# A change to a kernel

A Trainium2 kernel in raw Bass. Each change is traced through the code before it is run; then its result is given, and at the end why.

## The inputs

From the reference program:

~~~python
D_MODEL = 1024
BATCH = 1
SEQ = 1024
DEPTH = 1
NSA_HEADS = 8
NSA_KV_GROUPS = 2
NSA_HEAD_DIM = 64
NSA_WIDTH = NSA_HEADS * NSA_HEAD_DIM
NSA_KV_DIM = NSA_KV_GROUPS * NSA_HEAD_DIM
CMP_LEN = 32
CMP_STRIDE = 16
CMP_HIDDEN = 64
SEL_BLOCK = 64
SEL_TOPK = 16
WINDOW = 512
Q_BLOCK = 128
FORCE_BONUS = 1.0e4
MLSTM_HEADS = 4
MLSTM_HEAD_DIM = 128
MLSTM_WIDTH = MLSTM_HEADS * MLSTM_HEAD_DIM
MLSTM_CONV = 4
MLSTM_CHUNK = 64
IN_SIZES = (NSA_WIDTH, NSA_KV_DIM, NSA_KV_DIM, NSA_KV_DIM, NSA_KV_DIM, NSA_KV_DIM, NSA_KV_DIM, NSA_HEADS * 3,
            MLSTM_WIDTH, MLSTM_WIDTH, MLSTM_WIDTH, MLSTM_WIDTH, MLSTM_HEADS, MLSTM_HEADS)
D_IN = 3360
MIX_WIDTH = NSA_WIDTH + MLSTM_WIDTH
MEM_LEN = 256
MEM_HEADS = 4
MEM_HEAD_DIM = D_MODEL // MEM_HEADS
D_FF = 2816
FFN_CONV = 3
EPS = 1e-6
kernel_name = 'hymba_nsa_mlstm_convffn_block'
~~~

The reference program's inputs, by name, type and shape:

~~~text
x: float32 [1, 1024, 1024]
mem: float32 [1, 256, 1024]
g_mix: float32 [1, 1024]
w_in: float32 [1, 1024, 3360]
cmp_pos_k: float32 [1, 32, 64]
cmp_w1_k: float32 [1, 2048, 64]
cmp_w2_k: float32 [1, 64, 64]
cmp_pos_v: float32 [1, 32, 64]
cmp_w1_v: float32 [1, 2048, 64]
cmp_w2_v: float32 [1, 64, 64]
mlstm_conv_w: float32 [1, 4, 1024]
mlstm_b_i: float32 [1, 4]
mlstm_b_f: float32 [1, 4]
g_head_nsa: float32 [1, 512]
g_head_mlstm: float32 [1, 512]
w_out: float32 [1, 1024, 1024]
g_mem_q: float32 [1, 1024]
g_mem_kv: float32 [1, 1024]
w_mem_q: float32 [1, 1024, 1024]
w_mem_k: float32 [1, 1024, 1024]
w_mem_v: float32 [1, 1024, 1024]
w_mem_o: float32 [1, 1024, 1024]
g_ffn: float32 [1, 1024]
w_up: float32 [1, 1024, 5632]
ffn_conv_w: float32 [1, 3, 5632]
w_down: float32 [1, 2816, 1024]
g_final: float32 [1024]
~~~

## The kernel

This version passes the check below. Parts that the changes do not touch are left out, as marked.

~~~python
from contextlib import ExitStack, contextmanager
import concourse.bass as bass
from concourse import mybir
FP32 = mybir.dt.float32
FP32R = mybir.dt.float32r
ACT = mybir.ActivationFunctionType
ALU = mybir.AluOpType
AX = mybir.AxisListType
P = 128
D = 1024
SEQ = 1024
KT = D // P
TT = SEQ // P
HALF = 512
NH, G, DH = 8, 2, 64
CMP_LEN, CMP_STRIDE, CMP_HID = 32, 16, 64
NCMP = (SEQ - CMP_LEN) // CMP_STRIDE + 1
WT = 512 // P
MH, MDH, TAPS = 4, 128, 4
MEMT = 256 // P
# ... lines 21 to 25 left out
EPS = 1e-6
# ... lines 27 to 38 left out
GH = NH // G
P_COLS = 66 * P
T_LAG = 2560
FIRST_BANK = 2
# ... lines 43 to 49 left out
    _, _, br, _, n = part_of(s)
# ... lines 51 to 57 left out
        _, _, br, _, n = part_of(s)
# ... lines 59 to 64 left out
    for _, job in due:
        steps.append(("o", job, 0))
    return steps
STEPS = key_steps()
# ... lines 69 to 72 left out
    at, free, spans, top = [], [], [], 0
# ... lines 74 to 81 left out
        free.append(max(old, default=0))
# ... lines 83 to 86 left out
    order, done, scored, turned = [], 0, 0, 0
# ... lines 88 to 130 left out
    up, down = w["w_up"][0], w["w_down"][0]
# ... lines 132 to 156 left out
    def __init__(self, sem, step=1):
        self.sem, self.step, self.n, self.loops = sem, step, 0, []
    def add(self, k=1):
        self.n += k
    def value(self, behind=0):
        v = (self.n - behind) * self.step
        assert v > 0
        for i, per in self.loops:
            v = i * (per * self.step) + v
        return v
    def past(self, k):
        return bool(self.loops) or self.n > k
    def next(self):
        self.n += 1
        return self.value()
    def up(self, k=1):
        self.n += k
        return self.step * k
# ... lines 175 to 177 left out
    def resize(self, size):
        self.size, self.start = size, self.chunks.n
    def bank(self):
        return (self.chunks.n - self.start) % self.size
@contextmanager
def engine_loop(eng, turns, per_turn):
    with eng.Fori(0, turns) as i:
        began = {t: t.n for t, _ in per_turn}
        for t, per in per_turn:
            t.loops.append((i, per))
        yield i
        off = [(t.sem, t.n - began[t], per) for t, per in per_turn if t.n - began[t] != per]
        assert not off, off
        for t, per in per_turn:
            t.loops.pop()
            t.n = began[t] + per * turns
def build(nc, x_rows, mem, w_tiles, params, cmp_first, cmp_second, gate_bias, final_gain, out):
    ctx = ExitStack()
    with ctx:
        KB = 1024
        BASE = 16 * KB + 128
        END = 229344
        def at(name, offset, shape, dt=FP32):
            size = 4
            for s in shape[1:]:
                size *= s
            assert BASE + offset + size <= END, (name, BASE + offset + size - END)
            return nc.alloc_sbuf_tensor_at(name, shape, dt, offset=BASE + offset)
# ... lines 206 to 213 left out
        h_hi = keep("h_hi", [P, KT, SEQ], FP32R)
        h_lo = keep("h_lo", [P, KT, SEQ], FP32R)
        w_raw = [keep(f"w_raw{s}", [P, KT * P]) for s in range(2)]
        w_hi = [keep(f"w_hi{s}", [P, KT * P], FP32R) for s in range(2)]
        w_lo_at = cursor[0]
        w_lo = [keep(f"w_lo{s}", [P, KT * P], FP32R) for s in range(2)]
        ident = keep("ident", [P, P])
        ones = keep("ones", [P, 1])
        N_GAIN, N_CM, N_POS, N_CF = 6 * KT, TAPS * 2 * MH, 2 * CMP_STRIDE, FTAPS * 2 * FT
        par = keep("par", [P, N_GAIN + N_CM + N_POS + N_CF])
        gains = par[:, 0:N_GAIN].rearrange("p (n k) -> p n k", k=KT)
        G_MIX, G_HEAD, G_MQ, G_MKV, G_FFN, G_FIN = range(6)
        conv_m = par[:, N_GAIN:N_GAIN + N_CM].rearrange("p (t k) -> p t k", t=TAPS)
# ... lines 227 to 230 left out
        log_in = keep("log_in", [P, TT, MH])
        den_floor = keep("den_floor", [P, TT, MH])
        ssq = keep("ssq", [P, TT, NH + MH])
        rstd = keep("rstd", [P, TT, NH + MH])
# ... lines 235 to 239 left out
        mmask = keep("mmask", [P, P])
        ident_r = keep("ident_r", [P, P], FP32R)
        col_r = keep("col_r", [P, 2, TT], FP32R)
        FREE = cursor[0]
# ... lines 244 to 249 left out
        r_in = at("r_in", FREE + 72 * KB, [P, SEQ])
# ... lines 251 to 257 left out
        o_nsa = at("o_nsa", FREE + 56 * KB, [P, TT, NH * DH])
# ... lines 259 to 287 left out
        q_dram = nc.dram_tensor("q_dram", (2, NH, DH, SEQ), FP32)
        o_gate = at("o_gate", FREE, [P, MH, SEQ])
        u_raw = at("u_raw", FREE + 16 * KB, [P, 4 + SEQ])
        c = FREE + 20 * KB + 32
        u_conv = at("u_conv", c, [P, SEQ])
        mq_hi = at("mq_hi", c + 4 * KB, [P, SEQ], FP32R)
        mq_lo = at("mq_lo", c + 8 * KB, [P, SEQ], FP32R)
        mk_hi = at("mk_hi", c + 12 * KB, [P, SEQ], FP32R)
        mk_lo = at("mk_lo", c + 16 * KB, [P, SEQ], FP32R)
        mv_feat = at("mv_feat", c + 20 * KB, [P, SEQ])
# ... lines 298 to 306 stand in the diff
        acc = at("acc", FREE, [P, SEQ])
        r_bc = at("r_bc", FREE + 4 * KB, [P, SEQ])
        x_t = at("x_t", FREE + 16 * KB, [P, KT, SEQ])
        hm_hi = at("hm_hi", FREE + 48 * KB, [P, KT, MEM], FP32R)
        hm_lo = at("hm_lo", FREE + 56 * KB, [P, KT, MEM], FP32R)
        mem_tok = at("mem_tok", FREE + 64 * KB, [P, MEMT, D])
# ... lines 313 to 316 left out
        xq = at("xq", FREE + 96 * KB, [P, 2, SEQ])
# ... lines 318 to 324 stand in the diff
        w_raw += [at(f"w_raw{s}", FREE + (104 + 4 * (s - 2)) * KB, [P, KT * P]) for s in (2, 3)]
# ... lines 326 to 340 left out
        def moved(name):
# ... lines 342 to 346 left out
            ks, cs = {"b11": (lo_k, left), "b21": (hi_k, left), "b22": (hi_k, right), "t3": (lo_k, right)}[name]
# ... lines 348 to 359 left out
        ps = ctx.enter_context(nc.psum_tensor("ps", [P, 8, HALF], FP32))
        ps_flat = ps[:, :, :].rearrange("p b n -> p (b n)")
        names = {}
        for name in ("chunk_done chunk_freed tile_started weights_split w_loaded0 w_loaded1 w_hi_made pool_chain "
                     "masks_ready vector_chain hi_ready std_ready junk_written gains_loaded bias_loaded w1_loaded "
# ... lines 365 to 372 stand in the diff
                     "sum_made op_high op_ready z_stored0 z_stored1 z_loaded0 z_loaded1 z_loaded2 z_loaded3 z_high z_split z_used "
# ... lines 374 to 615 left out
        def _(pe):
# ... lines 617 to 623 stand in the diff
            r_col_ready, qk_ready, split_ready = t("r_col_ready"), t("qk_ready"), t("split_ready")
            sums_ready, spread_ready = t("sums_ready"), t("spread_ready")
            sq_used, tile_started, weights_split = t("sq_used"), t("tile_started"), t("weights_split")
# ... lines 627 to 630 left out
            ring = Ring(chunk_done)
            def open_chunk():
                if chunk_done.n >= ring.size:
                    pe.wait_ge(chunk_freed.sem, chunk_done.value(ring.size - 1))
                return ring.bank()
            def freed_now():
                pe.wait_ge(chunk_freed.sem, chunk_done.value())
            def product(out_ap, slot_k, x_hi, x_lo, first, last, tag=None):
                whi, wlo = slot_k
                ins = mm(out_ap, whi, x_hi, start=first, stop=False)
                if tag:
                    ins.then_inc(tile_started.sem, tile_started.up())
                mm(out_ap, whi, x_lo, start=False, stop=False)
                return mm(out_ap, wlo, x_hi, start=False, stop=last)
            def next_weights():
                pe.wait_ge(weights_split.sem, weights_split.next())
                return (weights_split.n - 1) % 2
            def each_piece(c, k):
                pe.wait_ge(h_ready.sem, h_ready.next())
            def gemm_tile(x_hi, x_lo, width=SEQ, wait_piece=None, skip=0, after_half=None):
                s = next_weights()
                for c in range(0, width, HALF):
                    if c and after_half:
                        after_half()
                    n = min(HALF, width - c)
                    b = open_chunk()
                    for k in range(KT):
                        if wait_piece:
                            wait_piece(c // HALF, k)
                        w = (w_hi[s][:, k * P:k * P + P], w_lo[s][:, k * P:k * P + P])
                        last = product(ps[:, b, 0:n], w, x_hi[:, k, c:c + n], x_lo[:, k, c:c + n],
                                       k == 0, k == KT - 1, tag=(c == 0 and k == 0))
                    last.then_inc(chunk_done.sem, chunk_done.up(1 + (skip if c + HALF >= width else 0)))
            def gemm_loop(turns, tiles, x_hi, x_lo, width=SEQ):
                per = tiles * ((width + HALF - 1) // HALF)
                assert per % 4 == 0
                with engine_loop(pe, turns, [(weights_split, tiles), (tile_started, tiles), (chunk_done, per)]):
                    for _ in range(tiles):
                        gemm_tile(x_hi, x_lo, width)
            def transposes(parts):
                b = open_chunk()
                for src, n, at_col in parts:
                    m = src.shape[-1]
                    last = transpose(ps[0:m, b, at_col:at_col + n], src, ident[0:n, 0:n])
                last.then_inc(chunk_done.sem, chunk_done.up())
# ... lines 676 to 818 left out
            for what, z in NSA_ORDER:
                if what == "s":
                    score_head(z)
                else:
                    kind, s, _ = STEPS[z]
# ... lines 824 to 830 left out
                        summed += 1
# ... lines 832 to 840 stand in the diff
                    transposes([(mv_feat[:, (4 * q + j) * P:(4 * q + j + 1) * P], P, j * P) for j in range(4)])
                pe.wait_ge(qk_ready.sem, qk_ready.next())
                for j, a, e in pieces:
                    b = open_chunk()
# ... lines 845 to 878 stand in the diff
            gemm_loop(KT // 4, 4, hm_hi, hm_lo, MEM)
            freed_now()
# ... lines 881 to 885 left out
            freed_now()
            with engine_loop(pe, XH, [(weights_split, 2), (tile_started, 2), (chunk_done, 20), (xv_ready, 1)]) as hd:
# ... lines 888 to 1026 left out
        def _(act):
            t = View()
            chunk_done, chunk_freed, conv_done = t("chunk_done"), t("chunk_freed"), t("conv_done")
# ... lines 1030 to 1036 stand in the diff
            block_low, q_stored = t("block_low"), [t("q_stored0", 16), t("q_stored1", 16)]
            silu_done, sq_ready, sq_used = t("silu_done"), t("sq_ready"), t("sq_used")
            ssq_ready, std_ready = t("ssq_ready"), t("std_ready")
            x_exp_ready, x_shift_ready = t("x_exp_ready"), t("x_shift_ready")
            z_made, col_ready, tap_ready = t("z_made"), t("col_ready"), t("tap_ready")
            kv_hi_made, tile_started, y_t_ready = t("kv_hi_made"), t("tile_started"), t("y_t_ready")
            w_loaded0, w_loaded1 = t("w_loaded0", 16), t("w_loaded1", 16)
            mem_loaded = t("mem_loaded", 16)
            q_split = t("q_split")
            xh_loaded = t("xh_loaded", 16)
            f = act.activation
            ring = Ring(chunk_done)
            def chunk():
                b = ring.bank()
                act.wait_ge(chunk_done.sem, chunk_done.next())
                return b
            def freed_now():
                act.wait_ge(chunk_freed.sem, chunk_done.value())
# ... lines 1055 to 1136 left out
            act.wait_ge(t("m_negated").sem, t("m_negated").next())
# ... lines 1138 to 1173 left out
            for what, z in NSA_ORDER:
# ... lines 1175 to 1179 left out
                kind, s, _ = STEPS[z]
# ... lines 1181 to 1190 left out
            act.wait_ge(ssq_ready.sem, ssq_ready.next())
# ... lines 1192 to 1208 stand in the diff
                    chunk_done.add(1)
                    a2 = a + P if a == P * j else a
# ... lines 1211 to 1259 stand in the diff
                    f(h_hi[:, k, cs], src[:, k, cs], ACT.Copy,
                      scale=1.0 if gain is None else gains[:, gain, k:k + 1]).then_inc(hi_ready.sem, hi_ready.up())
            act.wait_ge(mem_loaded.sem, mem_loaded.value())
            for i in range(MEMT):
                f(sq[0][:, :], mem_tok[:, i, :], ACT.Square, accum_out=ssq[:, i, 0:1]).then_inc(
                    junk_written.sem, junk_written.up())
                act.wait_ge(junk_written.sem, junk_written.value())
# ... lines 1267 to 1281 stand in the diff
            tile_started.add(FIRST_KV)
            for n in range(2 * KT):
                slot = (FIRST_KV + n) % 2
                act.wait_ge(w_loaded[slot].sem, w_loaded[slot].next())
                act.wait_ge(tile_started.sem, tile_started.value())
                f(w_hi[slot][:, :], w_raw[slot][:, :], ACT.Copy).then_inc(kv_hi_made.sem, kv_hi_made.up())
                tile_started.add(1)
# ... lines 1289 to 1419 left out
            for i in range(TT):
                act.wait_ge(y_t_ready.sem, y_t_ready.next())
                f(sq[i % 2][:, :], ps_flat[:, 2 * (i % 4) * HALF:2 * (i % 4) * HALF + D], ACT.Square,
                  accum_out=ssq[:, i, 0:1]).then_inc(junk_written.sem, junk_written.up())
                act.wait_ge(junk_written.sem, junk_written.value())
                f(rstd[:, i, 0:1], ssq[:, i, 0:1], ACT.Sqrt, scale=1.0 / D, bias=EPS).then_inc(
                    std_ready.sem, std_ready.up())
        @block.vector
        def _(dve):
            t = View()
            chunk_done, chunk_freed, conv_done = t("chunk_done"), t("chunk_freed"), t("conv_done")
# ... lines 1431 to 1439 stand in the diff
            r_col_ready, split_ready = t("r_col_ready"), t("split_ready")
            sq_ready, sq_used, ssq_ready = t("sq_ready"), t("sq_used"), t("ssq_ready")
            std_ready, col_ready, sums_ready = t("std_ready"), t("col_ready"), t("sums_ready")
# ... lines 1443 to 1447 left out
            tt, ts, stt = dve.tensor_tensor, dve.tensor_scalar, dve.scalar_tensor_tensor
            ring = Ring(chunk_done)
            def chunk(k=1):
                assert chunk_freed.n == chunk_done.n
                b = ring.bank()
                chunk_done.add(k)
                dve.wait_ge(chunk_done.sem, chunk_done.value())
                return b
            def both(b):
                assert b % 2 == 0
                return ps_flat[:, b * HALF:b * HALF + SEQ]
            def wait_hi():
                dve.wait_ge(hi_ready.sem, hi_ready.next())
            def low(out_lo, src, hi, gain=None):
                if gain is None:
                    return tt(out_lo, src, hi.bitcast(FP32), ALU.subtract)
                return stt(out_lo, src, gain, hi.bitcast(FP32), ALU.mult, ALU.subtract)
# ... lines 1465 to 1468 left out
            def add_square(u, total=acc, squares=sq):
                dve.wait_ge(sq_ready.sem, sq_ready.next())
                dve.wait_ge(sq_used.sem, sq_used.value())
                tt(total[:, :], total[:, :], squares[u][:, :], ALU.add).then_inc(sq_used.sem, sq_used.up())
# ... lines 1473 to 1585 left out
            ts(m_rows[:, :], m_rows[:, :], -1.0, None, ALU.mult).then_inc(t("m_negated").sem, t("m_negated").up())
# ... lines 1587 to 1675 left out
            tt(nsa_sq, nsa_v, nsa_v, ALU.mult).then_inc(vector_chain.sem, vector_chain.up())
            dve.wait_ge(vector_chain.sem, vector_chain.value())
            dve.tensor_reduce(ssq[:, :, 0:NH], nsa_sq.rearrange("p (t h d) -> p t h d", h=NH, d=DH),
                              AX.X, ALU.add).then_inc(ssq_ready.sem, ssq_ready.up())
            std_ready.add(1)
            dve.wait_ge(std_ready.sem, std_ready.value())
            dve.reciprocal(rstd[:, :, 0:NH], rstd[:, :, 0:NH]).then_inc(vector_chain.sem, vector_chain.up())
            dve.wait_ge(vector_chain.sem, vector_chain.value())
            for i in range(TT):
                tt(o_nsa[:, i, :].rearrange("p (h d) -> p h d", d=DH),
                   o_nsa[:, i, :].rearrange("p (h d) -> p h d", d=DH),
# ... lines 1687 to 1726 stand in the diff
                tt(mv_feat[:, :], both(b), r_in[:, :], ALU.mult).then_inc(chunk_freed.sem, chunk_freed.up(4))
                chunk_done.add(2)
                dve.wait_ge(m_loaded.sem, m_loaded.next())
# ... lines 1730 to 1741 stand in the diff
                                         ps[:, b, :].rearrange("p (t d) -> p t d", d=P)).then_inc(
                                             chunk_freed.sem, chunk_freed.up())
                decay_ready.add(1)
                for n, (j, a, e) in enumerate(pieces):
                    b = chunk()
                    a2 = a + P if a == P * j else a
                    first = tri_at(j, a // P)
                    if a2 < e:
                        decay_ready.add(1)
                    dve.wait_ge(decay_ready.sem, decay_ready.value())
                    if a2 > a:
                        ins = tt(tri[:, first, :], ps[:, b, 0:P], u_conv[:, j * P:j * P + P], ALU.mult)
                        if a2 < e:
                            ins.then_inc(vector_chain.sem, vector_chain.up())
                    if a2 < e:
                        at_blk = first + (a2 - a) // P
# ... lines 1758 to 1825 stand in the diff
                    for u in range(2):
                        b = chunk(2)
                        dst = x_flat[:, bass.ds(dve.snap(i * (2 * SEQ) + (KT - 2 * turns + u) * SEQ), SEQ)]
                        tt(dst, both(b), dst, ALU.add).then_inc(chunk_freed.sem, chunk_freed.up(2))
                    for u in range(2):
                        add_square(u)
                dve.wait_ge(chunk_freed.sem, chunk_freed.value())
            def split_low(src, n0, n1, gain=None):
                for n in range(n0, n1):
                    k, cs = n % KT, slice(n // KT * HALF, n // KT * HALF + HALF)
                    wait_hi()
                    low(h_lo[:, k, cs], src[:, k, cs], h_hi[:, k, cs],
                        None if gain is None else gains[:, gain, k:k + 1]).then_inc(h_ready.sem, h_ready.up())
            dve.wait_ge(std_ready.sem, std_ready.next())
            dve.reciprocal(rstd[:, 0:MEMT, 0:1], rstd[:, 0:MEMT, 0:1]).then_inc(vector_chain.sem, vector_chain.up())
            dve.wait_ge(vector_chain.sem, vector_chain.value())
            for i in range(MEMT):
                ins = ts(mem_tok[:, i, :], mem_tok[:, i, :], rstd[:, i, 0:1], None, ALU.mult)
                if i < MEMT - 1:
# ... lines 1845 to 1864 stand in the diff
                slot = (FIRST_KV + kv_hi_made.n - 1) % 2
                low(w_lo[slot][:, :], w_raw[slot][:, :], w_hi[slot][:, :]).then_inc(
                    t("weights_split").sem, t("weights_split").up())
            def take_kv(n):
                b = chunk()
# ... lines 1870 to 1890 left out
            with engine_loop(dve, XH, [(chunk_done, 20), (chunk_freed, 20), (x_shift_ready, TT), (x_exp_ready, TT), (vector_chain, TT),
# ... lines 1892 to 1909 left out
                for what, i in X_ORDER:
# ... lines 1911 to 1918 left out
                    else:
# ... lines 1920 to 1925 left out
                        else:
                            at_x = dve.snap(hd * (2 * SEQ) + (i % 2 * SEQ + i // 2 * HALF))
                            ins = dve.tensor_copy(x_flat[:, bass.ds(at_x, HALF)], ps[:, b, :])
# ... lines 1929 to 1932 left out
            residual_loop()
            columns_start(4)
# ... lines 1935 to 1943 stand in the diff
            def bank(p, q):
                return ps[:, 4 * (p % 2) + q, :]
            def second_sum(p):
                if PLAIN <= p < FT:
                    dve.wait_ge(t("p1_taken").sem, p - PLAIN + 1)
                    after_product(p, 3)
                    tt(u_sum[:, :], p1_sum[:, :], bank(p, 3), ALU.add).then_inc(u_made.sem, u_made.up())
# ... lines 1951 to 1953 left out
            def scaled(p, i):
                b = (4 * (p % 2) + 2 * i) * HALF
                tt(ps_flat[:, b:b + SEQ], ps_flat[:, b:b + SEQ], r_bc[:, :], ALU.mult).then_inc(up_ready.sem, up_ready.up())
# ... lines 1957 to 2059 left out
_INS = ["x_rows", "mem", "w_tiles", "params", "cmp_first", "cmp_second", "gate_bias", "final_gain"]
def kernel(**inputs):
# ... lines 2062 to 2073 left out
    for name in _INS:
        a = np.ascontiguousarray(inputs[name])
        arrays[f"in_{name}"] = a
        args.append(nc.dram_tensor(f"in_{name}", a.shape, mybir.dt.from_np(a.dtype), kind="ExternalInput").ap())
    args.append(nc.dram_tensor("out_y", (1, SEQ, D), FP32, kind="ExternalOutput").ap())
# ... lines 2079 to 2081 left out
~~~

## The check

Each version is built for the chip and then run in the instruction-level simulator with its race detector on. The run must end, and the outputs must be finite and agree with the reference within bounds. A version can fail by a data race, a semaphore race, a deadlock, NaN or inf, wrong values, a read of memory that it has not written, or a refusal by the build. The simulator fills memory that was never written with NaN and refuses most reads of bytes that still belong to an earlier tile. The race detector takes semaphore waits and drains, with what follows from them, as order. Queue order serves between TensorE's matmuls and transposes, except in the row-tile case below; on another engine it does not order a compute instruction's write after an earlier compute instruction's read, whatever the distance. It also counts as data races, when nothing orders them, two engines on one PSUM bank and 32-partition quadrant, reads included; two matmuls from different row tiles of one tiling mode into one bank and quadrant; and two Pool instructions in which different Q7 cores both read or both write the same 16 partitions, the cores being counted from each operand's start partition. A wait on an engine's compute instruction covers its earlier compute instructions. Most reads of SBUF or PSUM bytes last written under another tensor's name are refused, padding included.

## Change 1, to the kernel above

~~~diff
--- before.py
+++ after.py
@@ -298,9 +298,7 @@
         m_bc = at("m_bc", c + 24 * KB, [P, SEQ])
         decay = [at(f"decay{b}", c + (28 + 2 * b) * KB, [P, HALF]) for b in range(2)]
         m_dram = nc.dram_tensor("m_dram", (MH, SEQ), FP32)
-        head_a = at("head_a", c + 32 * KB + 512, [P, 2, TT])
         head_d = at("head_d", c + 32 * KB + 576, [P, 4, TT])
-        head_w = at("head_w", c + 32 * KB + 704, [P, 2, TAPS])
         h_mls = at("h_mls", FREE + 76 * KB, [P, TT, MH * MDH])
         mv_tok = at("mv_tok", FREE + 92 * KB, [P, TT, MDH + 4])
         tri = at("tri", FREE + 96 * KB + 128, [P, TT * (TT + 1) // 2, P])
@@ -318,7 +316,6 @@
         xp_t = at("xp_t", FREE + 104 * KB, [P, MEMT, SEQ])
         xv_h = at("xv_h", FREE + 112 * KB, [P, MEMT, XDH])
         xp = [at(f"xp{b}", FREE + (8 + b) * KB, [P, MEM]) for b in range(4)]
-        gated = [at(f"gated{b}", FREE + (48 + 2 * b) * KB, [P, HALF]) for b in range(4)]
         sq = [at(f"sq{b}", FREE + (8 + 4 * b) * KB, [P, SEQ]) for b in range(2)]
         x_dram = nc.dram_tensor("x_dram", (KT, P, SEQ), FP32)
         z_dram = nc.dram_tensor("z_dram", (FT, P, SEQ), FP32)
@@ -365,8 +362,8 @@
                      "wf_loaded0 wf_loaded1 wf_hi_made wf_split x_split kvp_ready q_split keys_ready "
                      "hid_ready khi_ready gates_ready f_abs_ready ln_step floor_ready log_rows_ready "
                      "q_stored0 q_stored1 q_loaded0 q_loaded1 head_scored head_shifted head_exped sums_inverted probs_scaled "
-                     "block_turned block_high block_low block_summed out_copied conv_ready silu_done qk_ready m_negated m_stored m_loaded diag_ready decay_ready hm_ready hm_taken "
-                     "xh_loaded gate_done ssq_ready mixed_ready split_ready mem_loaded mem_scaled sq_ready sq_used "
+                     "block_turned block_high block_low block_summed out_copied conv_ready silu_done qk_ready m_negated m_stored m_loaded diag_ready decay_ready hm_ready "
+                     "xh_loaded gate_done ssq_ready split_ready mem_loaded mem_scaled sq_ready sq_used "
                      "r_col_ready sums_ready col_ready spread_ready kv_hi_made tap_ready h_ready x_shift_ready "
                      "x_exp_ready xv_ready conv_done gelu_ready "
                      "z_made y_t_ready w_loaded2 w_loaded3 x_saved xg_made t_made t_split prod_done p1_taken p5_taken u_made pair_summed up_ready "
@@ -617,7 +614,7 @@
             t = View()
             chunk_done, chunk_freed, h_ready = t("chunk_done"), t("chunk_freed"), t("h_ready")
             hid_ready, log_rows_ready, masks_ready = t("hid_ready"), t("log_rows_ready"), t("masks_ready")
-            mem_scaled, mixed_ready = t("mem_scaled"), t("mixed_ready")
+            mem_scaled, hm_ready = t("mem_scaled"), t("hm_ready")
             head_scored, head_exped, probs_scaled = t("head_scored"), t("head_exped"), t("probs_scaled")
             block_turned, block_low, block_summed = t("block_turned"), t("block_low"), t("block_summed")
             q_loaded, out_copied = [t("q_loaded0", 16), t("q_loaded1", 16)], t("out_copied")
@@ -832,9 +829,16 @@
             block_low.n = len(STEPS)
             pe.wait_ge(block_low.sem, block_low.value())
             ring.resize(8)
-            with engine_loop(pe, MH, [(weights_split, 4), (tile_started, 4), (chunk_done, 32), (qk_ready, 1)]):
-                for z in range(3):
-                    gemm_tile(h_hi, h_lo, skip=2 if z == 2 else 0)
+            def turn_head(h):
+                pe.wait_ge(hm_ready.sem, h + 1)
+                for q in range(2):
+                    transposes([(h_mls[:, 4 * q + j, h * P:h * P + P], P, j * P) for j in range(4)])
+            for h in range(MH):
+                gemm_tile(h_hi, h_lo)
+                if h:
+                    turn_head(h - 1)
+                gemm_tile(h_hi, h_lo)
+                gemm_tile(h_hi, h_lo, skip=2)
                 gemm_tile(h_hi, h_lo)
                 pe.wait_ge(chunk_freed.sem, chunk_done.value(4))
                 for q in range(2):
@@ -845,34 +849,51 @@
                     product(ps[:, b, 0:e - a], (mk_hi[:, j * P:j * P + P], mk_lo[:, j * P:j * P + P]),
                                      mq_hi[:, a:e], mq_lo[:, a:e], True, True).then_inc(
                                          chunk_done.sem, chunk_done.up())
+                turned = 0
+                if h == MH - 1:
+                    for k in range(4):
+                        for q in range(2):
+                            transposes([(o_nsa[:, 4 * q + j, k * P:k * P + P], P, j * P) for j in range(4)])
+                    turned = 8
                 for i in range(TT):
                     later = len(pieces) - 1 - pieces.index((i, P * i, min(P * i + HALF, SEQ)))
-                    pe.wait_ge(chunk_freed.sem, chunk_done.value(later + i))
+                    pe.wait_ge(chunk_freed.sem, chunk_done.value(later + turned + i))
                     b = open_chunk()
                     for j in range(i + 1):
                         last = mm(ps[:, b, 0:MDH + 1], tri[:, tri_at(j, i), :], mv_tok[:, j, 0:MDH + 1],
                                   start=j == 0, stop=j == i)
                     last.then_inc(chunk_done.sem, chunk_done.up())
-            freed_now()
-            ring.resize(4)
-            for f in range(KT):
-                if f == 4:
-                    pe.wait_ge(mixed_ready.sem, mixed_ready.next())
-                src = o_nsa if f < 4 else h_mls
-                for q in range(2):
-                    transposes([(src[:, 4 * q + j, (f % 4) * P:(f % 4) * P + P], P, j * P) for j in range(4)])
-            def mixed_piece(c, k):
-                if k == 0 and c == 0:
-                    pe.wait_ge(chunk_freed.sem, chunk_done.value(8))
-                if k >= 4:
-                    pe.wait_ge(split_ready.sem, 2 * (k - 4) + c + 1)
-            gemm_tile(h_hi, h_lo, wait_piece=mixed_piece)
-            gemm_tile(h_hi, h_lo)
-            gemm_loop(KT // 2 - 1, 2, h_hi, h_lo)
+            first_two, banks = [], []
+            for n in range(4):
+                pe.wait_ge(chunk_freed.sem, chunk_done.value(5 - n))
+                banks.append((ring.bank() + 2 + n) % 8)
+            def mixed(z, c, k0, k1):
+                for k in range(k0, k1):
+                    if k >= 4:
+                        pe.wait_ge(split_ready.sem, k - 3)
+                    w = (w_hi[first_two[z]][:, k * P:k * P + P], w_lo[first_two[z]][:, k * P:k * P + P])
+                    ins = product(ps[:, banks[2 * z + c], :], w, h_hi[:, k, c * HALF:c * HALF + HALF],
+                                  h_lo[:, k, c * HALF:c * HALF + HALF], k == 0, k == KT - 1, tag=(c == 0 and k == (0, KT - 1)[z]))
+                return ins
+            pe.wait_ge(chunk_freed.sem, chunk_done.value(8))
+            for z in range(2):
+                first_two.append(next_weights())
+                for c in range(2):
+                    mixed(z, c, 0, 4)
+                for c in range(2):
+                    mixed(z, c, 4, KT - 1)
+                    if z == 1 and c == 0:
+                        turn_head(MH - 1)
+            for z in range(2):
+                for c in range(2):
+                    mixed(z, c, KT - 1, KT).then_inc(chunk_done.sem, chunk_done.up())
+            for _ in range(KT - 2):
+                gemm_tile(h_hi, h_lo)
             pe.wait_ge(mem_scaled.sem, mem_scaled.next())
             for k in range(KT):
                 transposes([(mem_tok[:, j, k * P:k * P + P], P, j * P) for j in range(MEMT)])
             freed_now()
+            ring.resize(4)
             token_sums(acc, 4)
             gemm_loop(KT // 4, 4, hm_hi, hm_lo, MEM)
             spread_roots()
@@ -1030,7 +1051,7 @@
             conv_ready, decay_ready, diag_ready = t("conv_ready"), t("decay_ready"), t("diag_ready")
             f_abs_ready, floor_ready, gate_done = t("f_abs_ready"), t("floor_ready"), t("gate_done")
             gates_ready, gelu_ready, hi_ready = t("gates_ready"), t("gelu_ready"), t("hi_ready")
-            hid_ready, hm_ready, hm_taken = t("hid_ready"), t("hm_ready"), t("hm_taken")
+            hid_ready, hm_ready, split_ready = t("hid_ready"), t("hm_ready"), t("split_ready")
             junk_written, khi_ready, ln_step = t("junk_written"), t("khi_ready"), t("ln_step")
             head_shifted, head_exped, out_copied = t("head_shifted"), t("head_exped"), t("out_copied")
             block_turned, block_high, block_summed = t("block_turned"), t("block_high"), t("block_summed")
@@ -1192,17 +1213,15 @@
             f(rstd[:, :, 0:NH], ssq[:, :, 0:NH], ACT.Sqrt, scale=1.0 / DH, bias=EPS).then_inc(
                 std_ready.sem, std_ready.up())
             ring.resize(8)
-            with engine_loop(act, MH, [(chunk_done, 32), (conv_ready, 2), (hi_ready, 2), (silu_done, 2),
-                                       (diag_ready, 1), (decay_ready, 12), (hm_ready, 1),
-                                       (hm_taken, 1), (gate_done, 1), (m_loaded, 1)]) as h:
-                act.dma_start(m_bc[:, :], m_dram[bass.ds(h, 1), :].to_broadcast([P, SEQ])).then_inc(
+            for h in range(MH):
+                act.dma_start(m_bc[:, :], m_dram[h:h + 1, :].to_broadcast([P, SEQ])).then_inc(
                     m_loaded.sem, m_loaded.up())
                 for hi, scale in ((mq_hi, MDH ** -0.5), (mk_hi, 1.0)):
                     act.wait_ge(conv_ready.sem, conv_ready.next())
                     f(u_conv[:, :], u_conv[:, :], ACT.Silu).then_inc(silu_done.sem, silu_done.up())
                     act.wait_ge(silu_done.sem, silu_done.value())
                     f(hi[:, :], u_conv[:, :], ACT.Copy, scale=scale).then_inc(hi_ready.sem, hi_ready.up())
-                chunk_done.add(8 + 2 + 2)
+                chunk_done.add(8 + 2 + 2 + (2 if h else 0))
                 act.wait_ge(diag_ready.sem, diag_ready.next())
                 f(u_conv[:, :], u_conv[:, :], ACT.Exp).then_inc(decay_ready.sem, decay_ready.up())
                 for n, (j, a, e) in enumerate(pieces):
@@ -1211,49 +1230,40 @@
                     if a2 < e:
                         if n >= 2:
                             act.wait_ge(chunk_freed.sem, chunk_done.value(2))
-                        f(decay[n % 2][:, 0:e - a2], m_bc[:, a2:e], ACT.Exp, bias=head_a[:, 0, j:j + 1]).then_inc(
+                        f(decay[n % 2][:, 0:e - a2], m_bc[:, a2:e], ACT.Exp, bias=log_in[:, j, h:h + 1]).then_inc(
                             decay_ready.sem, decay_ready.up())
-                f(o_gate[:, bass.ds(h, 1), :], o_gate[:, bass.ds(h, 1), :], ACT.Sigmoid).then_inc(
-                    gate_done.sem, gate_done.up())
+                f(o_gate[:, h, :], o_gate[:, h, :], ACT.Sigmoid).then_inc(gate_done.sem, gate_done.up())
+                if h == MH - 1:
+                    for k in range(4):
+                        for c in range(2):
+                            b = chunk()
+                            if k == c == 0:
+                                act.wait_ge(decay_ready.sem, decay_ready.value())
+                                act.dma_start(x_t[:, 3:KT, :], x_rows[3:KT, :, :].rearrange("k p s -> p k s")).then_inc(
+                                    xh_loaded.sem, xh_loaded.up())
+                            f(h_hi[:, k, c * HALF:c * HALF + HALF], ps[:, b, :], ACT.Copy,
+                              scale=gains[:, G_HEAD, k:k + 1]).then_inc(hi_ready.sem, hi_ready.up())
+                    act.wait_ge(chunk_freed.sem, chunk_done.value(8))
+                    for k in range(MH - 1):
+                        f(h_hi[:, 4 + k, :], o_gate[:, k, :], ACT.Copy).then_inc(hi_ready.sem, hi_ready.up())
+                    act.dma_start(mem_tok[:, :, :], mem[0, :, :].rearrange("(t p) d -> p t d", p=P)).then_inc(
+                        mem_loaded.sem, mem_loaded.up())
                 chunk_done.add(8)
-                act.wait_ge(hm_ready.sem, hm_ready.next())
-                f(h_mls[:, :, bass.ds(act.snap(h * MDH), MDH)],
-                                    u_conv[:, :].rearrange("p (t d) -> p t d", d=MDH), ACT.Copy).then_inc(
-                                        hm_taken.sem, hm_taken.up())
-            ring.resize(4)
-            ssq_ready.add(MH)
-            act.wait_ge(ssq_ready.sem, ssq_ready.value())
-            hm_taken.add(1)
-            act.wait_ge(hm_taken.sem, hm_taken.value())
-            act.dma_start(x_t[:, :, :], x_rows.rearrange("k p s -> p k s")).then_inc(xh_loaded.sem, xh_loaded.up())
-            f(rstd[:, :, NH:NH + MH], ssq[:, :, NH:NH + MH], ACT.Sqrt, scale=1.0 / MDH, bias=EPS).then_inc(
-                std_ready.sem, std_ready.up())
-            for k in range(4):
-                for c in range(2):
-                    b = chunk()
-                    f(h_hi[:, k, c * HALF:c * HALF + HALF], ps[:, b, :], ACT.Copy,
-                                   scale=gains[:, G_HEAD, k:k + 1]).then_inc(hi_ready.sem, hi_ready.up())
-            for k in range(4, 8):
-                for c in range(2):
-                    chunk_done.add(1)
-                    freed_now()
-                    f(h_hi[:, k, c * HALF:c * HALF + HALF], gated[2 * (k % 2) + c][:, :], ACT.Copy).then_inc(
-                        hi_ready.sem, hi_ready.up())
-            act.wait_ge(chunk_done.sem, chunk_done.value())
-            act.dma_start(mem_tok[:, :, :], mem[0, :, :].rearrange("(t p) d -> p t d", p=P)).then_inc(
-                mem_loaded.sem, mem_loaded.up())
+                act.wait_ge(ssq_ready.sem, ssq_ready.next())
+                f(head_d[:, 3, :], head_d[:, 2, :], ACT.Sqrt, scale=1.0 / MDH, bias=EPS).then_inc(
+                    std_ready.sem, std_ready.up())
+            act.wait_ge(hm_ready.sem, MH)
+            act.dma_start(x_t[:, 0:3, :], x_rows[0:3, :, :].rearrange("k p s -> p k s")).then_inc(
+                xh_loaded.sem, xh_loaded.up())
+            chunk_done.add(2)
+            freed_now()
+            f(h_hi[:, KT - 1, :], o_gate[:, MH - 1, :], ACT.Copy).then_inc(hi_ready.sem, hi_ready.up())
+            act.wait_ge(split_ready.sem, MH)
             def square(u, src):
                 freed_now()
                 act.wait_ge(sq_used.sem, sq_used.value(1))
                 f(sq[u][:, :], src, ACT.Square).then_inc(sq_ready.sem, sq_ready.up())
                 sq_used.add(1)
-            def square_loop(turns=KT // 2):
-                x_flat = x_t[:, :, :].rearrange("p k s -> p (k s)")
-                with engine_loop(act, turns, [(chunk_done, 4), (sq_ready, 2), (sq_used, 2)]) as i:
-                    for u in range(2):
-                        chunk_done.add(2)
-                        at_tile = act.snap(i * (2 * SEQ) + (KT - 2 * turns + u) * SEQ)
-                        square(u, x_flat[:, bass.ds(at_tile, SEQ)])
             def split_hi(src, n0, n1, gain=None):
                 for n in range(n0, n1):
                     k, cs = n % KT, slice(n // KT * HALF, n // KT * HALF + HALF)
@@ -1267,15 +1277,14 @@
             f(rstd[:, 0:MEMT, 0:1], ssq[:, 0:MEMT, 0:1], ACT.Sqrt, scale=1.0 / D, bias=EPS).then_inc(
                 std_ready.sem, std_ready.up())
             sq_used.add(2)
-            chunk_done.add(2)
-            square(0, x_t[:, 0, :])
-            chunk_done.add(2)
-            square(1, x_t[:, 1, :])
-            square_loop(KT // 2 - 1)
+            for k in range(KT):
+                chunk_done.add(2)
+                square(k % 2, x_t[:, k, :])
             for k in range(KT):
                 b = chunk()
                 f(hm_hi[:, k, :], ps[:, b, 0:MEM], ACT.Copy, scale=gains[:, G_MKV, k:k + 1]).then_inc(
                     hi_ready.sem, hi_ready.up())
+            ring.resize(4)
             w_loaded = [w_loaded0, w_loaded1]
             w_loaded0.add((FIRST_KV + 1) // 2)
             w_loaded1.add(FIRST_KV // 2)
@@ -1431,9 +1440,9 @@
             conv_ready, decay_ready, diag_ready = t("conv_ready"), t("decay_ready"), t("diag_ready")
             f_abs_ready, gate_done, gates_ready = t("f_abs_ready"), t("gate_done"), t("gates_ready")
             gelu_ready, h_ready, hi_ready = t("gelu_ready"), t("h_ready"), t("hi_ready")
-            hm_ready, hm_taken, khi_ready = t("hm_ready"), t("hm_taken"), t("khi_ready")
+            hm_ready, khi_ready = t("hm_ready"), t("khi_ready")
             ln_step, log_rows_ready, mem_scaled = t("ln_step"), t("log_rows_ready"), t("mem_scaled")
-            mixed_ready, qk_ready, m_loaded = t("mixed_ready"), t("qk_ready"), t("m_loaded", 16)
+            qk_ready, m_loaded = t("qk_ready"), t("m_loaded", 16)
             head_scored, head_shifted, head_exped = t("head_scored"), t("head_shifted"), t("head_exped")
             sums_inverted, probs_scaled = t("sums_inverted"), t("probs_scaled")
             block_high, block_low = t("block_high"), t("block_low")
@@ -1687,40 +1696,41 @@
                    rstd[:, i, 0:NH, None].to_broadcast([P, NH, DH]), ALU.mult).then_inc(
                        vector_chain.sem, vector_chain.up())
             dve.memset(u_raw[:, 0:4], 0.0).then_inc(vector_chain.sem, vector_chain.up())
-            dve.memset(mv_tok[:, :, MDH:MDH + 1], 1.0).then_inc(hm_taken.sem, hm_taken.up())
-            CH_C = 38
+            dve.memset(mv_tok[:, :, MDH:MDH + 1], 1.0).then_inc(vector_chain.sem, vector_chain.up())
             ring.resize(8)
-            with engine_loop(dve, MH, [(chunk_done, 32), (chunk_freed, 32), (ssq_ready, 1), (vector_chain, CH_C), (conv_ready, 2), (hi_ready, 2),
-                                       (qk_ready, 1), (m_loaded, 1), (diag_ready, 1),
-                                       (decay_ready, 12), (hm_ready, 1), (hm_taken, 1)]) as h:
-                dve.tensor_copy(head_w[:, 0, :], conv_m[:, :, bass.ds(h, 1)]).then_inc(
-                    vector_chain.sem, vector_chain.up())
-                dve.tensor_copy(head_w[:, 1, :], conv_m[:, :, bass.ds(dve.snap(h + MH), 1)]).then_inc(
-                    vector_chain.sem, vector_chain.up())
-                dve.tensor_copy(head_a[:, 0, :], log_in[:, :, bass.ds(h, 1)]).then_inc(
-                    vector_chain.sem, vector_chain.up())
-                dve.tensor_copy(head_a[:, 1, :], den_floor[:, :, bass.ds(h, 1)]).then_inc(
-                    vector_chain.sem, vector_chain.up())
-                dve.wait_ge(hm_taken.sem, hm_taken.value())
-                for s, (hi, lo, scale) in enumerate(((mq_hi, mq_lo, MDH ** -0.5), (mk_hi, mk_lo, 1.0))):
+            hv = u_raw[:, 4:4 + SEQ].rearrange("p (t d) -> p t d", d=MDH)
+            cv = u_conv[:, :].rearrange("p (t d) -> p t d", d=MDH)
+            def chained(ins):
+                ins.then_inc(vector_chain.sem, vector_chain.up())
+                dve.wait_ge(vector_chain.sem, vector_chain.value())
+            def gate_head(h):
+                b = chunk(2)
+                dve.wait_ge(gate_done.sem, h + 1)
+                stt(o_gate[:, h, :], both(b), gains[:, G_HEAD, 4 + h:5 + h], o_gate[:, h, :], ALU.mult, ALU.mult).then_inc(
+                    chunk_freed.sem, chunk_freed.up(2))
+            def split_head(h):
+                wait_hi()
+                low(h_lo[:, 4 + h, :], o_gate[:, h, :], h_hi[:, 4 + h, :]).then_inc(split_ready.sem, split_ready.up())
+            for h in range(MH):
+                for n, (hi, lo, scale) in enumerate(((mq_hi, mq_lo, MDH ** -0.5), (mk_hi, mk_lo, 1.0))):
+                    tap = lambda k: conv_m[:, k, n * MH + h:n * MH + h + 1]
                     b = chunk(2)
                     tt(u_raw[:, 4:4 + SEQ], both(b), r_in[:, :], ALU.mult).then_inc(chunk_freed.sem, chunk_freed.up(2))
                     dve.wait_ge(chunk_freed.sem, chunk_freed.value())
                     dve.wait_ge(vector_chain.sem, vector_chain.value())
-                    ts(u_conv[:, :], u_raw[:, 4:4 + SEQ], head_w[:, s, TAPS - 1:TAPS], None, ALU.mult).then_inc(
-                        vector_chain.sem, vector_chain.up())
-                    dve.wait_ge(vector_chain.sem, vector_chain.value())
+                    chained(ts(u_conv[:, :], u_raw[:, 4:4 + SEQ], tap(TAPS - 1), None, ALU.mult))
                     for k in range(1, TAPS):
-                        ins = stt(u_conv[:, :], u_raw[:, 4 - k:4 - k + SEQ], head_w[:, s, TAPS - 1 - k:TAPS - k],
-                                  u_conv[:, :], ALU.mult, ALU.add)
+                        ins = stt(u_conv[:, :], u_raw[:, 4 - k:4 - k + SEQ], tap(TAPS - 1 - k), u_conv[:, :],
+                                  ALU.mult, ALU.add)
                         if k < TAPS - 1:
-                            ins.then_inc(vector_chain.sem, vector_chain.up())
-                            dve.wait_ge(vector_chain.sem, vector_chain.value())
+                            chained(ins)
                     ins.then_inc(conv_ready.sem, conv_ready.up())
                     wait_hi()
                     ins = low(lo[:, :], u_conv[:, :], hi[:, :], scale)
-                    if s == 0:
+                    if n == 0:
                         ins.then_inc(vector_chain.sem, vector_chain.up())
+                        if h:
+                            gate_head(h - 1)
                     else:
                         ins.then_inc(qk_ready.sem, qk_ready.up())
                 b = chunk(2)
@@ -1730,12 +1740,10 @@
                 dve.wait_ge(qk_ready.sem, qk_ready.value())
                 for j in range(TT):
                     js = slice(j * P, j * P + P)
-                    ins = stt(u_conv[:, js], m_bc[:, js], head_a[:, 0, j:j + 1], mmask[:, :], ALU.add, ALU.min)
-                    if j < TT - 1:
-                        ins.then_inc(vector_chain.sem, vector_chain.up())
+                    ins = stt(u_conv[:, js], m_bc[:, js], log_in[:, j, h:h + 1], mmask[:, :], ALU.add, ALU.min)
                 ins.then_inc(diag_ready.sem, diag_ready.up())
                 b = chunk(2)
-                tt(o_gate[:, bass.ds(h, 1), :].rearrange('p h s -> p (h s)'), both(b), r_in[:, :], ALU.mult).then_inc(chunk_freed.sem, chunk_freed.up(2))
+                tt(o_gate[:, h, :], both(b), r_in[:, :], ALU.mult).then_inc(chunk_freed.sem, chunk_freed.up(2))
                 for q in range(2):
                     b = chunk()
                     dve.tensor_copy(mv_tok[:, 4 * q:4 * q + 4, 0:MDH],
@@ -1758,68 +1766,35 @@
                         ins = tt(tri[:, at_blk:at_blk + (e - a2) // P, :].rearrange("p b t -> p (b t)"),
                                  ps[:, b, a2 - a:e - a], decay[n % 2][:, 0:e - a2], ALU.mult)
                     ins.then_inc(chunk_freed.sem, chunk_freed.up())
-                hv = u_raw[:, 4:4 + SEQ].rearrange("p (t d) -> p t d", d=MDH)
+                if h == MH - 1:
+                    for k in range(4):
+                        for c in range(2):
+                            b = chunk()
+                            wait_hi()
+                            cs = slice(c * HALF, c * HALF + HALF)
+                            low(h_lo[:, k, cs], ps[:, b, :], h_hi[:, k, cs], gains[:, G_HEAD, k:k + 1]).then_inc(
+                                chunk_freed.sem, chunk_freed.up())
+                    for k in range(MH - 1):
+                        split_head(k)
                 for i in range(TT):
                     b = chunk()
                     dve.tensor_copy(hv[:, i, :], ps[:, b, 0:MDH]).then_inc(vector_chain.sem, vector_chain.up())
                     dve.tensor_copy(head_d[:, 0, i:i + 1], ps[:, b, MDH:MDH + 1]).then_inc(
                         chunk_freed.sem, chunk_freed.up())
                 dve.wait_ge(chunk_freed.sem, chunk_freed.value())
-                stt(head_d[:, 1, :], head_d[:, 0, :], -1.0, head_d[:, 0, :], ALU.mult, ALU.max).then_inc(
-                    vector_chain.sem, vector_chain.up())
-                dve.wait_ge(vector_chain.sem, vector_chain.value())
-                tt(head_d[:, 1, :], head_d[:, 1, :], head_a[:, 1, :], ALU.max).then_inc(
-                    vector_chain.sem, vector_chain.up())
-                dve.wait_ge(vector_chain.sem, vector_chain.value())
-                dve.reciprocal(head_d[:, 1, :], head_d[:, 1, :]).then_inc(vector_chain.sem, vector_chain.up())
-                dve.wait_ge(vector_chain.sem, vector_chain.value())
-                cv = u_conv[:, :].rearrange("p (t d) -> p t d", d=MDH)
-                tt(cv, hv, head_d[:, 1, :, None].to_broadcast([P, TT, MDH]), ALU.mult).then_inc(
+                chained(stt(head_d[:, 1, :], head_d[:, 0, :], -1.0, head_d[:, 0, :], ALU.mult, ALU.max))
+                chained(tt(head_d[:, 1, :], head_d[:, 1, :], den_floor[:, :, h], ALU.max))
+                chained(dve.reciprocal(head_d[:, 1, :], head_d[:, 1, :]))
+                chained(tt(cv, hv, head_d[:, 1, :, None].to_broadcast([P, TT, MDH]), ALU.mult))
+                chained(tt(hv, cv, cv, ALU.mult))
+                dve.tensor_reduce(head_d[:, 2, :], hv, AX.X, ALU.add).then_inc(ssq_ready.sem, ssq_ready.up())
+                dve.wait_ge(std_ready.sem, std_ready.next())
+                chained(dve.reciprocal(head_d[:, 3, :], head_d[:, 3, :]))
+                tt(h_mls[:, :, h * MDH:h * MDH + MDH], cv, head_d[:, 3, :, None].to_broadcast([P, TT, MDH]), ALU.mult).then_inc(
                     hm_ready.sem, hm_ready.up())
-                dve.wait_ge(hm_ready.sem, hm_ready.value())
-                tt(hv, cv, cv, ALU.mult).then_inc(vector_chain.sem, vector_chain.up())
-                dve.wait_ge(vector_chain.sem, vector_chain.value())
-                dve.tensor_reduce(head_d[:, 2, :], hv, AX.X, ALU.add).then_inc(vector_chain.sem, vector_chain.up())
-                dve.wait_ge(vector_chain.sem, vector_chain.value())
-                dve.tensor_copy(ssq[:, :, bass.ds(dve.snap(h + NH), 1)], head_d[:, 2, :, None]).then_inc(
-                    ssq_ready.sem, ssq_ready.up())
-                hm_taken.add(1)
-            ring.resize(4)
-            dve.wait_ge(hm_taken.sem, hm_taken.value())
-            std_ready.add(1)
-            dve.wait_ge(std_ready.sem, std_ready.value())
-            dve.reciprocal(rstd[:, :, NH:NH + MH], rstd[:, :, NH:NH + MH]).then_inc(vector_chain.sem, vector_chain.up())
-            dve.wait_ge(vector_chain.sem, vector_chain.value())
-            for i in range(TT):
-                ins = tt(h_mls[:, i, :].rearrange("p (h d) -> p h d", d=MDH),
-                         h_mls[:, i, :].rearrange("p (h d) -> p h d", d=MDH),
-                         rstd[:, i, NH:NH + MH, None].to_broadcast([P, MH, MDH]), ALU.mult)
-            ins.then_inc(mixed_ready.sem, mixed_ready.up())
-            for k in range(4):
-                for c in range(2):
-                    b = chunk()
-                    wait_hi()
-                    cs = slice(c * HALF, c * HALF + HALF)
-                    low(h_lo[:, k, cs], ps[:, b, :], h_hi[:, k, cs], gains[:, G_HEAD, k:k + 1]).then_inc(
-                        chunk_freed.sem, chunk_freed.up())
-            gate_done.add(MH)
-            dve.wait_ge(gate_done.sem, gate_done.value())
-            def gated_piece(n):
-                k, c = 4 + n // 2, n % 2
-                b = chunk()
-                if n >= 4:
-                    dve.wait_ge(split_ready.sem, n - 3)
-                stt(gated[n % 4][:, :], ps[:, b, :], gains[:, G_HEAD, k:k + 1], o_gate[:, k - 4, c * HALF:c * HALF + HALF],
-                    ALU.mult, ALU.mult).then_inc(chunk_freed.sem, chunk_freed.up())
-            gated_piece(0)
-            for n in range(8):
-                k, c = 4 + n // 2, n % 2
-                if n < 7:
-                    gated_piece(n + 1)
-                dve.wait_ge(chunk_freed.sem, chunk_freed.value())
-                wait_hi()
-                low(h_lo[:, k, c * HALF:c * HALF + HALF], gated[n % 4][:, :], h_hi[:, k, c * HALF:c * HALF + HALF]).then_inc(
-                    split_ready.sem, split_ready.up())
+            gate_head(MH - 1)
+            dve.wait_ge(chunk_freed.sem, chunk_freed.value())
+            split_head(MH - 1)
             def residual_loop(turns=KT // 2):
                 with engine_loop(dve, turns, [(chunk_done, 4), (chunk_freed, 4), (sq_ready, 2), (sq_used, 2)]) as i:
                     x_flat = x_t[:, :, :].rearrange("p k s -> p (k s)")
@@ -1845,20 +1820,22 @@
                     ins.then_inc(vector_chain.sem, vector_chain.up())
             ins.then_inc(mem_scaled.sem, mem_scaled.up())
             clear_sums(acc)
-            t("xh_loaded", 16).add(1)
+            t("xh_loaded", 16).add(2)
             dve.wait_ge(t("xh_loaded", 16).sem, t("xh_loaded", 16).value())
-            for u in range(2):
-                b = chunk(2)
-                tt(x_t[:, u, :], both(b), x_t[:, u, :], ALU.add).then_inc(chunk_freed.sem, chunk_freed.up(2))
-            for u in range(2):
-                add_square(u)
-            residual_loop(KT // 2 - 1)
+            for n in range(0, KT, 2):
+                for k in (n, n + 1):
+                    b = chunk(2)
+                    tt(x_t[:, k, :], both(b), x_t[:, k, :], ALU.add).then_inc(chunk_freed.sem, chunk_freed.up(2))
+                for u in range(2):
+                    add_square(u)
+            dve.wait_ge(chunk_freed.sem, chunk_freed.value())
             for k in range(KT):
                 b = chunk()
                 wait_hi()
                 low(hm_lo[:, k, :], ps[:, b, 0:MEM], hm_hi[:, k, :], gains[:, G_MKV, k:k + 1]).then_inc(
                     chunk_freed.sem, chunk_freed.up())
             columns_start(4)
+            ring.resize(4)
             kv_hi_made = t("kv_hi_made")
             def low_weights():
                 dve.wait_ge(kv_hi_made.sem, kv_hi_made.next())
@@ -1935,9 +1912,6 @@
             split_low(x_t, 0, 2 * KT, G_FFN)
             columns_end()
             prod_done, up_ready, u_made = t("prod_done"), t("up_ready"), t("u_made")
-            def chained(ins):
-                ins.then_inc(vector_chain.sem, vector_chain.up())
-                dve.wait_ge(vector_chain.sem, vector_chain.value())
             def after_product(p, k):
                 prod_done.n = 7 * p + k
                 dve.wait_ge(prod_done.sem, prod_done.value())
~~~

### Trace

1. Hunks in order.
 - Allocation: `head_a`, `head_w`, `gated` go. `head_d` stays at its offset.
 - Names: `hm_taken`, `mixed_ready` go.
 - PE: `mixed_ready` becomes `hm_ready`. The head loop is unrolled with `turn_head`. The `o_nsa` transposes move into head 3. The first two output tiles are interleaved over four banks, and `ring.resize(4)` moves later.
 - ACT: heads are unrolled, with copies into `h_hi`, split `x_t` loads, a sqrt on `head_d`, and `square_loop` removed.
 - DVE: heads are unrolled. `gate_head` and `split_head` are new, `chained` is moved up, normalisation is per head, the residual is unrolled, and `xh_loaded` is counted to 2.

2. Chunk counts. `pieces` has 12 entries (j=0..3 two each, j=4..7 one each). PE head 0: q 2, k 2, v 2+2 skipped, o 2, mv 2, pieces 12, sums 8 = 32. Heads 1 and 2 add `turn_head`: 34. Head 3 also adds 8: 42. The sum is 142; the last `turn_head` makes 144. The old code had 128+16 = 144, so later totals agree. ACT: `8 + 2 + 2 + (2 if h else 0)`, 12, 8 in head 3, 8, then 2: also 144. DVE takes q, `gate_head(h - 1)`, k, v, o, the same order as PE. Head starts fall on banks 0, 0, 2, 4; every pair starts even, so `assert b % 2 == 0` holds.

3. Does `turned` keep the `tri` wait right? At sum i, `chunk_done.n` is base+12+turned+i, and `value(later + turned + i)` leaves base+12-later, the count through the needed piece. For head 3, i=0, later=11: base+1. Right. The mv wait `value(4)` lands just after v's two chunks, and v's free jumps by 4, so it still means v was taken.

4. Interleaved banks. Let N=142. `turn_head(MH - 1)` takes banks N, N+1 mod 8 = 6, 7. `banks` becomes 0, 1, 2, 3. Bank 0 was last chunk N-6=136; `value(5)` is 137, so it is freed. Bank 3 was chunk 139; `value(2)` is 140. The turn opens 142 on `value(7)`=135, chunk 134 being its predecessor. The next ordinary tile opens chunk 148 on bank 4 after 141, its predecessor being 140. Each bank holds one accumulation group with `k == 0` as its start, so no group clears another's written bits. The Trainium skill's PSUM page makes a start clear its own bank only.

5. Can chunk completion be signalled early? The mixed groups add to `chunk_done` only in the final loop, after both turns. DVE waits 144 for the gate and 146 for `x_t` 0, which is z=0, c=0 and 1. TensorE matmuls complete in order, by the skill's TensorE page. The order matches `banks[2 * z + c]`.

6. Weight slots. Tile z=0 tags its k=0 product. Tile z=1 is tagged at c=0, k=7, after all of z=0. So the second count is raised only when slot z=0 is finished with, and the next weights cannot overwrite it early. The weights of z=1 need only the z=0 tag. No cycle here.

7. Is there a wait cycle around `split_ready`? k=4,5,6 wait 1,2,3, met by `split_head(0..2)` before DVE's sums. k=7 waits 4: DVE needs `gate_head(3)`, whose transposes come before any k=7 product; ACT needs `freed_now()` at 144, raised by that gate. `turn_head` waits `hm_ready` 4, which needs ACT's sqrt and the sums only. Closed.

8. `h_hi`/`h_lo` overwrites. ACT writes k=0..3 after `chunk()` on transposes that PE issues after every head gemm; in-order completion covers those reads. k=4..6 follow the same waits; k=7 comes later. `hi_ready` on both sides is 8, then 8, 3, 1. DVE reads each transpose bank only after `wait_hi()`, so ACT and DVE do not share a bank at once.

9. `o_gate`. DVE writes the product, ACT applies Sigmoid after piece waits that cover that product, and `gate_head` waits `gate_done` h+1. ACT's copies of rows 0..2 wait `value(8)`, past pieces and so past `gate_head(2)`. `sq[0]` lies on row 2, `sq[1]` on row 3, `acc` on row 0. ACT waits `split_ready` MH before any square; DVE's `clear_sums(acc)` follows `wait_hi` and later completed DVE waits that cover row 0.

10. `x_t` loads, offsets from FREE. Rows 3..7 cover 28K..48K: the last 32 bytes of `mq_hi`, then `mq_lo`, `mk_hi`, `mk_lo`, `mv_feat`, and most of `m_bc`. ACT has waited on the first `o_nsa` transpose, so PE's piece and mv reads are complete; DVE's `m_bc` reads ended before `diag_ready`; `act.wait_ge(decay_ready.sem, decay_ready.value())` covers ACT's own. Rows 0..2 cover 16K..28K: `u_raw`, `u_conv`, `mq_hi`. They are sent after `hm_ready` MH, the last `cv` read. DVE waits for 32, the sum of both DMAs, so the shared semaphore is not read at an ambiguous partial value.

11. `mem_tok` (64K..72K) lies on `o_nsa`; its DMA follows the wait on all 8 transposes. `hm_hi` on `decay` and `head_d` is written much later.

12. DVE chain with `hm_taken` gone. `hm_taken` ordered ACT's read of `u_conv`; ACT no longer makes it. `tensor_reduce` reads `hv`; the next write of `u_raw` comes after `std_ready`, which ACT raises after `ssq_ready`. The last `cv` read precedes the next head's `tt(u_raw...)`, whose `chunk_freed` wait precedes `ts(u_conv...)`. The `m_bc` reload follows ACT's `ssq_ready` wait, after all pieces. n=0's `low` reads `u_conv`; n=1's `chunk_freed` wait covers it. The eight diagonal `stt` write disjoint slices, and the last one signals.

13. Small operands. `head_d[:, 2, :]` is written by the reduce, row 3 by ACT, then read by the reciprocal after `std_ready.next()`. Counts: 2, then 4, then memory = 7 on both sides. `conv_m[:, k, n * MH + h...]` selects what `head_w` held. `log_in` and `den_floor` are kept tensors. `stt` has a single PSUM input.

14. Ring and squares. PE resizes after `freed_now`, ACT and DVE after the eight memory chunks, all at one count. DVE's residual keeps two products then two squares, and ACT's `k % 2` matches. `chained` is defined earlier in the same function, so later uses resolve.

15. `square_loop` is deleted; a call in ACT's left-out lines would fail by name. The deciding lines are left out, and no printed line calls it after the change.

16. Weighing: no printed access or wait fails. The riskiest new access is the early `x_t` load over operands of head 3, closed by the `chunk()` wait together with the `decay_ready` wait. The forecast is a pass; what remains is the unseen part of ACT.

Verdict before the run: it passes the check (chance of passing: 80 in 100).

### Result

The version passed the check. It also gave the right result on a Trainium2 chip.

## Why change 1 passed

A near version failed with a data race:

~~~text
RaceCondition: Single-core race (core 0)
WRITE(x_t_149) without proper synchronization with prior op READ(m_bc_140) which is Activation instruction #500, but this WRITE is only synchronized with Activation instructions through #498. The current op is SDMA packets on HWDGE queue of Activation (qActDynamicHW) engines 0,1,2,3,4,5,6,7,8,9,10,11,12,13,14,15 (#13 on engine 0).
Prior Instruction I-11715 : ACT Activation wait:S[chunk_freed]>=155 out=[dt.float32@decay0_141_set:[[512, 128], [1, 128]]] in=[dt.float32@m_bc_140_set+896:[[1024, 128], [1, 128]], dt.float32@log_in_62_set+27:[[32, 128], [1, 1]], 1, 0] func=ActivationFunctionType.Exp  update:S[decay_ready]++1
[cut]
~~~

From that version to this one:

~~~diff
--- before.py
+++ after.py
@@ -874,5 +874,5 @@
                     w = (w_hi[first_two[z]][:, k * P:k * P + P], w_lo[first_two[z]][:, k * P:k * P + P])
                     ins = product(ps[:, banks[2 * z + c], :], w, h_hi[:, k, c * HALF:c * HALF + HALF],
-                                  h_lo[:, k, c * HALF:c * HALF + HALF], k == 0, k == KT - 1, tag=(c == 0 and k == 0))
+                                  h_lo[:, k, c * HALF:c * HALF + HALF], k == 0, k == KT - 1, tag=(c == 0 and k == (0, KT - 1)[z]))
                 return ins
             pe.wait_ge(chunk_freed.sem, chunk_done.value(8))
@@ -1239,4 +1239,5 @@
                             b = chunk()
                             if k == c == 0:
+                                act.wait_ge(decay_ready.sem, decay_ready.value())
                                 act.dma_start(x_t[:, 3:KT, :], x_rows[3:KT, :, :].rearrange("k p s -> p k s")).then_inc(
                                     xh_loaded.sem, xh_loaded.up())
~~~

The change loads `x_t[:, 3:KT, :]` from the ACT queue while head 3 is still being worked. `x_t` starts at `FREE + 16 * KB`, so rows 3 to 7 span 28 KB to 48 KB from `FREE`. `m_bc` begins at 44 KB + 32 bytes, so the load overwrites nearly all of it.

The wait in `chunk()` proves that PE reached the first `o_nsa` transpose. It does not prove that ACT's latest `Exp` over `m_bc` is finished. Issue order on ACT does not order a DMA write after an earlier ACT read. `act.wait_ge(decay_ready.sem, decay_ready.value())` does, because every such `Exp` increments `decay_ready`.

The near version lacks that line. It also differs in the `tag` of the interleaved tiles, which governs when the weight slots are reused and is not what the message reports. Its message names the write of `x_t` and an ACT read of `m_bc+896`, with bias at `log_in+27`. That is j = 6, h = 3 (6·4 + 3), where `a2` = 768 + 128 = 896. With n = 10 it writes `decay0`, as printed. For j = 7, `a2` equals `e`, so this is the final decay read. The message says the write was synchronized only through ACT #498, while the read is #500.

The deciding rule, that a wait must cover the read, comes from the check's text and the message.

The trace in hindsight. The forecast was right. Step 10 decided it: it placed rows 3 to 7 over `m_bc` and closed ACT's own reads with the `decay_ready` wait, exactly the line whose absence the near version's message shows. Step 16 named the same access as the riskiest.

Recounted: 32 + 34 + 34 + 42 = 142 chunks, 144 after the last turn; `banks` 0 to 3; `std_ready` reaches 7 with the memory root on both sides.

Step 15 rested on left-out ACT lines. The run settles its doubt: no hidden call of `square_loop` breaks the version.

To carry over. When a DMA load is moved earlier over a buffer that the issuing engine has just read, look for a wait on the semaphore that the last such read increments. A wait on another engine's compute instruction covers that engine's own earlier compute instructions and, of the other engines' reads, only those covered by the waits which that engine had passed, with what follows from them.
